# A change to a kernel

A Trainium2 kernel in raw Bass. Each change is traced through the code before it is run; then its result is given, and at the end why.

## The inputs

From the reference program:

~~~python
D_MODEL = 1024
BATCH = 1
SEQ = 512
DEPTH = 2
CHUNK = 64
EPS = 1e-6
HEAD_DIM = 64
ATTN_WIDTH = D_MODEL // 2
ATTN_HEADS = ATTN_WIDTH // HEAD_DIM
ROPE_DIM = HEAD_DIM // 4
ROPE_THETA = 500000.0
IDX_HEADS = 4
IDX_DIM = 64
IDX_SCALE = (IDX_DIM ** -0.5) * (IDX_HEADS ** -0.5)
TOPK_MAX = 256
QBLOCK = 64
CONV_WIDTH = D_MODEL // 2
CONV_GROUPS = 8
CONV_K = 3
N_BRANCH = 2
MLP_HIDDEN = 4 * D_MODEL
PROJ_SIZES = (ATTN_WIDTH, ATTN_WIDTH, ATTN_WIDTH, IDX_HEADS * IDX_DIM, IDX_DIM, IDX_HEADS,
              CONV_WIDTH, CONV_WIDTH, CONV_WIDTH, N_BRANCH * D_MODEL)
IN_COLS = sum(PROJ_SIZES)
DEPTH_2 = 1
ATTN_WIDTH_2 = D_MODEL // 2
ATTN_HEAD_DIM = 64
N_ATTN_HEADS = ATTN_WIDTH_2 // ATTN_HEAD_DIM
MLSTM_WIDTH = D_MODEL - ATTN_WIDTH_2
N_MLSTM_HEADS = 4
MLSTM_HEAD_DIM = MLSTM_WIDTH // N_MLSTM_HEADS
MLSTM_CHUNK = 64
CONV_WIDTH_2 = 4
DILATED_PATTERNS = ((128, 1), (512, 4), (2048, 16))
ATTN_BLOCK = 128
ATTN_SCALE = ATTN_HEAD_DIM ** -0.5
N_MOD = 6
def setup_inputs(seed=0):
    out = dict(first_inputs(seed))
    for name, value in second_inputs(seed + 1).items():
        if name != "x":
            out[name + "_2"] = value
    return out
def setup_inputs(seed=0):
    import zlib
    import numpy as np
    out = dict(_drawn_inputs(seed))
    spreads = {}
    factors = {'g_mix_2': 5.21,
     'b_conv_2': 64.0,
     'b_igate_2': 64.0,
     'q_norm_g_2': 8.0,
     'k_norm_g_2': 8.0,
     'mlstm_norm_g_2': 22.047,
     'g_ffn_2': 11.193}
    for name, (base, spread) in spreads.items():
        noise = np.random.default_rng([zlib.crc32(name.encode()), seed]).standard_normal(out[name].shape)
        drawn = base * np.exp(spread * noise) if base else spread * noise
        out[name] = __import__('jax').numpy.asarray(drawn.astype(out[name].dtype))
    for name, factor in factors.items():
        out[name] = (out[name] * factor).astype(out[name].dtype)
    return out
~~~

## The kernel

This version passes the check below. Parts that the changes do not touch are left out, as marked.

~~~python
import numpy as np
from contextlib import ExitStack
import concourse.bass as bass
from concourse import mybir
F32 = mybir.dt.float32
F32R = mybir.dt.float32r
ALU = mybir.AluOpType
ACT = mybir.ActivationFunctionType
AX_X = mybir.AxisListType.X
P = 128
S = 512
D = 1024
KT = D // P
LAYERS = 2
HEADS, HD = 8, 64
IDX_HEADS = 4
TOPK = min(256, S // 4)
ATT = HEADS * HD
AT = ATT // P
TT = S // P
MH = 4
CHUNKS = 4
D_FF = 2816
FF_TILES = [8, 8, 6]
EPS = 1e-6
# ... lines 26 to 28 left out
BLK = 2048
B_IQ, B_IK, B_Q, B_K, B_V, B_CONV, B_YCONV, B_G1, B_G0, B_YATT, B_MIX, B_MLP = 0, 1, 2, 4, 6, 8, 14, 16, 20, 24, 26, 30
LAYER_BLOCKS = B_MLP + 8 * CHUNKS
C_QA, C_KA, C_VA, C_IF, C_QM, C_KM, C_VM, C_OG, C_OUT, C_FF = 0, 2, 4, 6, 7, 9, 11, 13, 15, 19
HEAD2_SLOT = 2 * C_IF
SECOND_BLOCKS = C_FF + sum(n + 4 for n in FF_TILES)
BLOCKS = LAYERS * LAYER_BLOCKS + SECOND_BLOCKS
def first_tile(j):
    return 2 * j + 2 * min(max(j - B_YCONV, 0), 2) + 2 * min(max(j - B_YATT, 0), 2)
LAYER_TILES = first_tile(LAYER_BLOCKS)
TRI = [0, 128, 384, 768, 1280]
TRT = [0, 512, 896, 1152, 1280]
# ... lines 41 to 47 stand in the diff
SP_GMIX, SP_GFFN, SP_GFIN, SP_BCONV, SP_WCONV, SP_QG, SP_KG, SP_MG, SP_BADA, SP_C, SP_BI, SP_BF, SP_G0, SP_N = (
    0, 8, 16, 24, 32, 64, 65, 66, 70, 118, 126, 127, 128, 136)
def nth(layer, per_layer, k, step=1):
    return layer * (per_layer * step) + k * step + step
def two_blocks(nc, weights, ada, consts, rope, tri_bias, mult_bias, tri_mask, layer_params, params, x_in, selectors, out):
    with ExitStack() as ctx:
        def sb(name, shape, dt=F32, scope=ctx):
            return scope.enter_context(nc.sbuf_tensor(name, shape, dt))
        x = sb("x", [P, KT, S])
        a_hi = sb("a_hi", [P, KT, S], F32R)
        a_lo = sb("a_lo", [P, KT, S], F32R)
        w_raw = sb("w_raw", [P, 2, BLK])
        w_hi = sb("w_hi", [P, 2, BLK], F32R)
        w_lo = sb("w_lo", [P, 2, BLK], F32R)
        v = sb("v", [P, TT, ATT])
        y_hi = sb("y_hi", [P, AT, S], F32R)
        y_lo = sb("y_lo", [P, AT, S], F32R)
        yc = sb("yc", [P, KT, S])
        g = sb("g", [P, KT, S])
        bias = sb("bias", [P, TRI[TT]])
        cs_rope = sb("cs_rope", [P, 2, S])
        cs_tok = sb("cs_tok", [P, 2, S])
        kc = sb("kc", [P, K_N])
        rms = sb("rms", [P, S])
        rms_col = sb("rms_col", [P, 3 * TT])
        lp = sb("lp", [P, LP_N])
        sp = sb("sp", [P, SP_N])
        mod = sb("mod", [P, 48])
        gs = sb("gs", [P, 2 * KT])
        cs = sb("cs", [P, KT])
        iw = sb("iw", [P, TT, IDX_HEADS])
        top = sb("top", [P, 8])
        peak = sb("peak", [P, 4 * TT])
# ... lines 81 to 87 stand in the diff
        k = sb("k", [P, AT, S], F32, one)
        iq = sb("iq", [P, 2, S], F32, one)
        ik = sb("ik", [P, 1, S], F32, one)
        pr = sb("pr", [P, TRI[TT]], F32, one)
        pt = sb("pt", [P, TRT[TT]], F32, one)
        one.close()
        two = ExitStack()
        b_hi = sb("b_hi", [P, KT, S], F32R, two)
        b_lo = sb("b_lo", [P, KT, S], F32R, two)
        two.close()
        one.enter_context(nc.sbuf_tensor("region_1", [P, 2 * KT * S], F32))
        ctx.enter_context(one)
        ps = [ctx.enter_context(nc.psum_tensor(f"ps{b}", [P, S], F32)) for b in range(8)]
        def sem(name):
            return ctx.enter_context(nc.semaphore(name))
# ... lines 103 to 107 left out
        w_lo_ready = sem("w_lo_ready")
        tile_done = sem("tile_done")
# ... lines 110 to 183 left out
        m_gap = sem("m_gap")
        m_decay = sem("m_decay")
        m_probs = sem("m_probs")
        m_num = sem("m_num")
        m_sq = sem("m_sq")
        m_ss = sem("m_ss")
        m_ms = sem("m_ms")
        m_root = sem("m_root")
        m_spread = sem("m_spread")
        m_turned = sem("m_turned")
        m_out = sem("m_out")
        m_hi = sem("m_hi")
        m_split = sem("m_split")
# ... lines 197 to 200 left out
        def wcols(t, slot, deep, kt, c0, n):
            return t[:, slot, :].rearrange("p (k c) -> p k c", k=deep)[:, kt, c0:c0 + n]
        rot_m, ident, ones, half = (kc[:, c:c + P] for c in (K_ROT, K_ID, K_ONES, K_HALF))
        acc = yc[:, KT - 1, :]
        nms, nroot, ntmp = g[:, 2, :], g[:, 3, :], g[:, 6, :]
        ada_w = v
        ada_p = yc[:, 0:4, :].rearrange("p a b -> p (a b)")
        ada_s = yc[:, 4, 0:256]
        mq, mk, mv = yc[:, 4:8, :], g[:, 0:4, :], yc[:, 0:4, :]
        og = [iq[:, 0, :], iq[:, 1, :], ik[:, 0, :], cs_rope[:, 0, :]]
        tri = cs_rope[:, 1, 0:P]
        sel = cs_tok[0:MH, 0, :]
# ... lines 213 to 218 stand in the diff
        def _(sync):
            sync.dma_start(w_raw[:, 0, :], weights[0]).then_inc(w_loaded[0], 16)
            for e in range(2):
                sync.dma_start(x[:, 4 * e:4 * e + 4, :], x_in[4 * e * P:4 * (e + 1) * P].rearrange("(n p) t -> p n t", p=P)
                               ).then_inc(x_loaded[e], 16)
            sync.dma_start(w_raw[:, 1, :], weights[1]).then_inc(w_loaded[1], 16)
            with sync.Fori(1, BLOCKS // 2) as pair:
                for s in range(2):
                    sync.wait_ge(w_lo_ready, pair * 2 + (s - 1))
                    sync.dma_start(w_raw[:, s, :], weights[bass.ds(pair * 2 + s, 1)].rearrange("a p n -> p (a n)")
                                   ).then_inc(w_loaded[s], 16)
            sync.wait_ge(w_lo_ready, BLOCKS - 2)
# ... lines 231 to 236 left out
        def _(pool):
            def split(n, s):
                pool.wait_ge(w_hi_ready, n + 1)
                nc.gpsimd.tensor_tensor(w_lo[:, s, :], w_raw[:, s, :], f32(w_hi[:, s, :]), ALU.subtract
                                        ).then_inc(w_lo_ready, 1)
# ... lines 242 to 246 left out
        def _(pe):
            def product(o, s, deep, depth, c0, m, hi, lo, ready=None):
                for kt in range(depth):
                    if ready is not None:
                        ready(kt)
                    wh, wl = wcols(w_hi, s, deep, kt, c0, m), wcols(w_lo, s, deep, kt, c0, m)
                    nc.tensor.matmul(o, wh, hi(kt), start=kt == 0, stop=False)
                    nc.tensor.matmul(o, wh, lo(kt), start=False, stop=False)
                    last = nc.tensor.matmul(o, wl, hi(kt), start=False, stop=kt == depth - 1)
                last.then_inc(tile_done, 1)
            def tile(L, t, s, deep, c0, hi, lo, m=P, depth=None, ready=None):
                pe.wait_ge(bank_free[t % 4], nth(L, LAYER_TILES // 4, t // 4))
                product(ps[t % 4][0:m, :], s, deep, depth or deep, c0, m,
                        lambda kt: hi[:, kt, :], lambda kt: lo[:, kt, :], ready)
            def tile_pair(o, s, src, ready):
                for kt in range(KT):
                    ready(kt)
                    for u in range(2):
                        wh, wl = wcols(w_hi, s, KT, kt, u * P, P), wcols(w_lo, s, KT, kt, u * P, P)
                        nc.tensor.matmul(o[u], wh, src[0][:, kt, :], start=kt == 0, stop=False)
                        nc.tensor.matmul(o[u], wh, src[1][:, kt, :], start=False, stop=False)
                        last = nc.tensor.matmul(o[u], wl, src[0][:, kt, :], start=False, stop=kt == KT - 1)
                        if kt == KT - 1:
                            last.then_inc(tile_done, 1)
            def token_tile(L, t, s, parts, c0, n):
                pe.wait_ge(bank_free[t % 4], nth(L, LAYER_TILES // 4, t // 4))
                for tt, col in parts:
                    o = ps[t % 4][:, col:col + n]
                    for kt in range(KT):
                        ah, al = (m[:, kt, tt * P:(tt + 1) * P] for m in (a_hi, a_lo))
                        wh, wl = wcols(w_hi, s, KT, kt, c0, n), wcols(w_lo, s, KT, kt, c0, n)
                        nc.tensor.matmul(o, ah, wh, start=kt == 0, stop=False)
                        nc.tensor.matmul(o, ah, wl, start=False, stop=False)
                        last = nc.tensor.matmul(o, al, wh, start=False, stop=kt == KT - 1)
                last.then_inc(tile_done, 1)
# ... lines 282 to 298 left out
            def transposes(L, h):
                pe.wait_ge(probs_ready, nth(L, HEADS, h))
# ... lines 301 to 305 left out
            def values(L, h):
                pe.wait_ge(pt_ready, nth(L, HEADS, h))
                if h > 0:
                    pe.wait_ge(head_copied, nth(L, HEADS, h - 1))
# ... lines 310 to 314 left out
            def beside(L, s):
# ... lines 316 to 338 left out
                h, part = divmod(s - HEAD_SLOT, 3)
# ... lines 340 to 350 left out
            with pe.Fori(0, LAYERS) as L:
                for j in range(B_MLP):
                    s, t = j % 2, first_tile(j)
                    pe.wait_ge(w_lo_ready, nth(L, LAYER_BLOCKS, j))
# ... lines 355 to 363 left out
                    elif B_YCONV <= j < B_G1 or B_YATT <= j < B_MIX:
                        if j == B_YCONV:
                            pe.wait_ge(cy_split, nth(L, AT, AT - 1))
                        if j == B_YATT:
                            pe.wait_ge(y_split, nth(L, AT, AT - 1))
# ... lines 369 to 372 left out
                    else:
                        src = (b_hi, b_lo) if j >= B_MIX else (a_hi, a_lo)
                        if j == B_IQ:
                            for u in range(2):
                                pe.wait_ge(bank_free[u], nth(L, LAYER_TILES // 4, 0))
                            tile_pair((ps[0][:, :], ps[1][:, :]), s, src,
                                      lambda kt: pe.wait_ge(x_split, nth(L, 2 * KT, kt)))
# ... lines 380 to 382 left out
                        for u in range(2):
                            ready = None
                            if j == B_MIX and u == 0:
                                def ready(kt):
                                    pe.wait_ge(merged_split, nth(L, KT, kt))
# ... lines 388 to 390 left out
                def chunk(c, first):
                    for b in range(8):
                        pe.wait_ge(w_lo_ready, nth(L, LAYER_BLOCKS, c * 8 + (B_MLP + b)))
                        if first and b == 0:
                            for u in range(2):
                                pe.wait_ge(bank_free[u], nth(L, LAYER_TILES // 4, first_tile(B_MLP) // 4))
                            tile_pair((ps[0][:, :], ps[1][:, :]), 0, (a_hi, a_lo),
                                      lambda kt: pe.wait_ge(x_split, nth(L, 2 * KT, KT + kt)))
                            sum_squares(L, 1)
                            continue
                        for u in range(2):
# ... lines 402 to 405 left out
                            if n == 8:
                                def ready(kt):
                                    pe.wait_ge(h_split, nth(L, 8 * CHUNKS, c * 8 + kt))
# ... lines 409 to 434 left out
            def start_pair(t, s, base):
                for u in range(2):
                    pe.wait_ge(bank_free[(t + u) % 4], nth(L, LAYER_TILES // 4, (t + u) // 4))
                tile_pair((ps[t % 4][:, :], ps[t % 4 + 1][:, :]), s, (a_hi, a_lo),
                          lambda kt: pe.wait_ge(xm_split, base + kt + 1))
            def qk_sums(r):
                pe.wait_ge(qn_sq, r + 1)
                if r == AT:
                    pe.wait_ge(qn_ms, 1)
                c = 8 * (r % AT)
# ... lines 445 to 448 left out
            def qk_turn(r):
# ... lines 450 to 452 left out
                for tt in range(TT):
                    last = nc.tensor.transpose(ps[4 + r % 2][:, tt * P:(tt + 1) * P],
                                               g[:, 2 + r % AT, tt * P:(tt + 1) * P], ident)
                last.then_inc(qn_turned, 1)
            for j in range(C_OUT):
                s, t = j % 2, 2 * j
                pe.wait_ge(w_lo_ready, nth(L, LAYER_BLOCKS, j))
                if j == 0:
                    start_pair(0, 0, 0)
                for u in range(2):
                    if C_VA <= j < C_IF or C_VM <= j < C_OG:
                        token_tile(L, t + u, s, [(2 * u, 0), (2 * u + 1, 256)], 0, 256)
                    elif j == C_IF:
                        tile(L, t + u, s, KT, u * MH, a_hi, a_lo, m=MH)
                    elif j > 0:
                        tile(L, t + u, s, KT, u * P, a_hi, a_lo)
                    if 1 <= t + u <= 8:
                        qk_sums(t + u - 1)
                    for first in (AT + 1, 2 * AT + 1):
                        if t + u - first in (0, 1):
                            for e in range(2):
                                qk_turn(first - AT - 1 + 2 * (t + u - first) + e)
                    h, part = divmod(t + u - HEAD2_SLOT, 2)
                    if part == 1 and 0 <= h < HEADS:
                        transposes(L, h)
                    if part == 0 and 1 <= h <= HEADS:
# ... lines 479 to 481 left out
                    if part == 0 and 0 <= h < HEADS:
                        if h == 0:
                            pe.wait_ge(qk_normed, 2 * AT)
# ... lines 485 to 487 left out
            for e, rows in enumerate((row_a, row_e)):
                for tt in range(TT):
                    c = MH * (TT * e + tt)
                    last = nc.tensor.transpose(ps[4][:, c:c + MH], rows[:, tt * P:(tt + 1) * P], ident[0:MH, 0:MH])
            last.then_inc(a_turned, 1)
            def m_start(h):
                if h > 0:
                    pe.wait_ge(m_gap, h)
                nc.tensor.matmul(ps[7][:, :], sel[:, h * P:(h + 1) * P], row_g, start=True, stop=True).then_inc(m_bc, 1)
                if h > 0:
                    pe.wait_ge(m_probs, h)
                for i in range(TT):
# ... lines 500 to 510 stand in the diff
            pe.wait_ge(head_copied, nth(L, HEADS, HEADS - 1))
            pe.wait_ge(a_cols, 1)
            pe.wait_ge(mc_silu, 2 * MH)
            pe.wait_ge(mv_ready, 1)
            m_start(0)
# ... lines 516 to 544 stand in the diff
                    pe.wait_ge(bank_free[t % 4], nth(L, LAYER_TILES // 4, t // 4))
                    product(ps[t % 4][:, :], j % 2, KT, KT, u * P, P,
                            lambda kt: y_hi[:, kt, :] if kt < AT else a_hi[:, kt - AT, :],
                            lambda kt: y_lo[:, kt, :] if kt < AT else a_lo[:, kt - AT, :])
            sum_squares(L, 2)
            turn_rms(L, 2)
            j, hid = C_FF, 0
            for nt in FF_TILES:
                for b in range(nt):
                    pe.wait_ge(w_lo_ready, nth(L, LAYER_BLOCKS, j))
                    if j == C_FF:
# ... lines 556 to 558 left out
                    for u in range(2):
                        tile(L, 2 * j + u, j % 2, KT, u * P, a_hi, a_lo)
                    j += 1
                for b in range(4):
                    pe.wait_ge(w_lo_ready, nth(L, LAYER_BLOCKS, j))
                    for u in range(2):
                        ready = None
                        if b + u == 0:
                            def ready(kt):
                                pe.wait_ge(h_split, nth(L, 8 * CHUNKS, hid + kt))
# ... lines 569 to 572 left out
        def _(act):
            def w_split(L, n, at=0):
                act.wait_ge(w_loaded[n % 2], nth(L, LAYER_BLOCKS // 2, at * 4 + n // 2, 16))
                nc.scalar.activation(w_hi[:, n % 2, :], w_raw[:, n % 2, :], ACT.Copy).then_inc(w_hi_ready, 1)
            def x_parts(n, gain):
                nc.scalar.activation(a_hi[:, n, :], x[:, n, :], ACT.Copy, scale=gain).then_inc(x_hi, 1)
                nc.scalar.activation(g[:, n % 2, :], x[:, n, :], ACT.Square).then_inc(x_sq, 1)
            def root(L, which):
                act.wait_ge(ms_ready, nth(L, 2, which))
                nc.scalar.activation(rms_col[:, 8:12], rms_col[:, 4:8], ACT.Sqrt).then_inc(root_ready, 1)
            def exps(L, h):
                act.wait_ge(masked, nth(L, HEADS, h))
                for i in range(TT):
                    nc.scalar.activation(pr[:, TRI[i]:TRI[i + 1]], pr[:, TRI[i]:TRI[i + 1]], ACT.Exp,
                                         bias=peak[:, 4 + i:5 + i], accum_out=peak[:, 8 + i:9 + i])
                act.drain().then_inc(exps_done, 1)
            def turned(L, h):
                act.wait_ge(probs_turned, nth(L, HEADS, h))
                nc.scalar.activation(pt[:, TRT[0]:TRT[1]], ps[4][:, :], ACT.Copy)
                nc.scalar.activation(pt[:, TRT[1]:TRT[2]], ps[5][:, 0:384], ACT.Copy)
                nc.scalar.activation(pt[:, TRT[3]:TRT[4]], ps[5][:, 384:512], ACT.Copy)
                nc.scalar.activation(pt[:, TRT[2]:TRT[3]], ps[6][:, 0:256], ACT.Copy)
                act.drain().then_inc(pt_ready, 1)
            def head_out(L, h):
                act.wait_ge(head_done, nth(L, HEADS, h))
                rows = slice(HD * (h % 2), HD * (h % 2) + HD)
                nc.scalar.activation(q[rows, h // 2, :], ps[7][rows, :], ACT.Copy).then_inc(head_copied, 1)
            def y_high(L, i):
                act.wait_ge(head_copied, nth(L, HEADS, 2 * i + 1))
                nc.scalar.activation(y_hi[:, i, :], q[:, i, :], ACT.Copy).then_inc(y_hi_ready, 1)
            act.dma_start(sp[:, :], params).then_inc(params_loaded, 16)
            act.wait_ge(params_loaded, 16)
            nc.scalar.activation(cs[:, :], sp[:, SP_C:SP_C + KT], ACT.Silu).then_inc(c_silu, 1)
# ... lines 606 to 615 left out
            def beside(L, s, t):
                b = t % 4
                if s in ROPE_SLOT:
# ... lines 619 to 621 left out
                    nc.scalar.activation(g[:, 4 + r % 2, :], ps[b][:, :], ACT.Copy).then_inc(raw_ready, 1)
# ... lines 623 to 638 left out
                if 2 * B_CONV <= s < 2 * B_YCONV and (s - 2 * B_CONV) % 6 >= 4:
                    i = 2 * ((s - 2 * B_CONV) // 6) + s % 2
                    act.wait_ge(cy_ready, nth(L, AT, i))
                    nc.scalar.activation(y_hi[:, i, :], g[:, 6 + s % 2, :], ACT.Copy).then_inc(cy_hi, 1)
                h, part = divmod(s - HEAD_SLOT, 3)
# ... lines 644 to 651 left out
                if 2 * B_G1 <= s < 2 * B_YATT:
                    i = s - 2 * B_G1
                    act.wait_ge(gate_ready, nth(L, 2 * KT, i))
                    nc.scalar.activation(g[:, i % 8, :], g[:, i % 8, :], ACT.Tanh, scale=0.5).then_inc(gate_tanh, 1)
            with act.Fori(0, LAYERS) as L:
                for j in range(B_MLP):
                    t0, t1 = first_tile(j), first_tile(j + 1)
                    for t in range(t0, t1):
                        act.wait_ge(tile_done, nth(L, LAYER_TILES, t))
# ... lines 661 to 672 left out
                        elif j < B_MIX:
                            n = t - first_tile(B_YATT)
                            act.wait_ge(merged_ready, nth(L, KT, n))
                            nc.scalar.activation(b_hi[:, n, :], g[:, n, :], ACT.Copy, scale=0.5).then_inc(merged_hi, 1)
# ... lines 677 to 683 left out
                def chunk(c, last):
                    for n in range(16):
                        act.wait_ge(tile_done, nth(L, LAYER_TILES, c * 16 + (first_tile(B_MLP) + n)))
# ... lines 687 to 693 left out
                        if n < 8:
                            act.wait_ge(h_ready, nth(L, 8 * CHUNKS, c * 8 + n))
                            nc.scalar.activation(b_hi[:, n, :], g[:, 6 + n % 2, :], ACT.Copy).then_inc(h_hi, 1)
# ... lines 697 to 707 left out
            for n in range(KT):
                act.wait_ge(x_ready, nth(L, 2 * KT, n))
                nc.scalar.activation(g[:, n, :], x[:, n, :], ACT.Square).then_inc(x_sq, 1)
            root(L, 1)
            def modulated(base, shift):
                for n in range(KT):
                    act.wait_ge(xm_ready, base + n + 1)
                    nc.scalar.activation(a_hi[:, n, :], g[:, 4 + n % 2, :], ACT.Identity,
                                         bias=mod[:, shift + n:shift + n + 1]).then_inc(xm_hi, 1)
            modulated(0, 0)
            def silu_tanh(i):
                act.wait_ge(mc_ready, i + 1)
                if i > 0:
                    act.wait_ge(mc_silu, i)
                nc.scalar.activation(mt[:, :], g[:, 4 + i % 2, :], ACT.Tanh, scale=0.5
                                     ).then_inc(mc_tanh, 1)
            for j in range(C_OUT):
                for u in range(2):
                    t = 2 * j + u
                    b = t % 4
                    act.wait_ge(tile_done, nth(L, LAYER_TILES, t))
                    if u:
                        w_split(L, j + 2)
                    if j < C_VA:
                        if t >= 2:
                            act.wait_ge(qn_ss, t - 1)
                        dst = q[:, t, :] if t < AT else k[:, t - AT, :]
                        nc.scalar.activation(dst, ps[b][:, :], ACT.Copy)
                        nc.scalar.activation(g[:, t % 2, :], ps[b][:, :], ACT.Square).then_inc(qn_sq, 1)
                        act.drain().then_inc(bank_free[b], 1)
                    if t in (AT, 2 * AT):
                        act.wait_ge(qn_ms, t // AT)
                        nc.scalar.activation(qcol[:, 1, :], qcol[:, 0, :], ACT.Sqrt).then_inc(qn_root, 1)
                    if C_VA <= j < C_IF or C_VM <= j < C_OG:
                        first = C_VA if j < C_IF else C_VM
                        dst, col = (v, mv)[first == C_VM], (j - first) * 256
                        for e in range(2):
                            last = nc.scalar.activation(dst[:, 2 * u + e, col:col + 256],
                                                        ps[b][:, 256 * e:256 * e + 256], ACT.Copy)
                        last.then_inc(bank_free[b], 1)
                        if t == 2 * first + 3:
                            act.drain().then_inc((v2_ready, mv_ready)[first == C_VM], 1)
                    if C_QM <= j < C_VM:
                        i = t - 2 * C_QM
                        if i >= 2:
                            act.wait_ge(mc_silu, i - 1)
# ... lines 754 to 760 stand in the diff
                        if i == MH - 1:
                            act.drain().then_inc(og_ready, 1)
                    if t == 2 * C_IF + 1:
                        act.wait_ge(f_ready, 1)
                        nc.scalar.activation(row_e, row_b, ACT.Abs)
                        act.drain()
# ... lines 767 to 803 stand in the diff
                    act.wait_ge(tile_done, nth(L, LAYER_TILES, t))
                    if u:
                        w_split(L, j + 2)
                    n = t - 2 * C_OUT
                    act.wait_ge(x_ready, nth(L, 2 * KT, KT + n))
                    nc.scalar.activation(g[:, n % 2, :], x[:, n, :], ACT.Square).then_inc(x_sq, 1)
            root(L, 2)
            modulated(KT, 3 * KT)
            j, hid = C_FF, 0
            for nt in FF_TILES:
                for b in range(nt + 4):
                    for u in range(2):
                        act.wait_ge(tile_done, nth(L, LAYER_TILES, 2 * j + u))
# ... lines 817 to 825 left out
                        elif b < nt:
                            n = hid + b - 1 + u
                            act.wait_ge(h_ready, nth(L, 8 * CHUNKS, n))
                            nc.scalar.activation(b_hi[:, n - hid, :], g[:, 6 + u, :], ACT.Copy).then_inc(h_hi, 1)
# ... lines 830 to 832 left out
        def _(dve):
            def tt(out_, a, b_, op):
                return nc.vector.tensor_tensor(out_, a, b_, op)
            def take(L, t, out_, scale):
                dve.wait_ge(tile_done, nth(L, LAYER_TILES, t))
                tt(out_, ps[t % 4][:, :], scale, ALU.mult).then_inc(bank_free[t % 4], 1)
            def refine(y, root_, mean, tmp, out_sem=None):
                nc.vector.reciprocal(y, root_)
                dve.drain()
                tt(tmp, y, y, ALU.mult)
                dve.drain()
                tt(tmp, tmp, mean, ALU.mult)
                dve.drain()
                nc.vector.tensor_scalar(tmp, tmp, -0.5, 1.5, ALU.mult, ALU.add)
                dve.drain()
                last = tt(y, y, tmp, ALU.mult)
                if out_sem is not None:
                    last.then_inc(out_sem, 1)
            def norm(L, which):
                dve.wait_ge(ss_done, nth(L, 2, which))
                nc.vector.tensor_scalar(rms_col[:, 4:8], ps[6][:, 0:TT], 1.0 / D, EPS, ALU.mult, ALU.add
                                        ).then_inc(ms_ready, 1)
                dve.wait_ge(root_ready, nth(L, 2, which))
                refine(rms_col[:, 0:4], rms_col[:, 8:12], rms_col[:, 4:8], rms_col[:, 8:12])
                dve.drain()
                nc.vector.tensor_copy(g[:, 2, :].rearrange("p (t c) -> p t c", t=TT),
                                      rms_col[:, 0:TT].unsqueeze(2).to_broadcast([P, TT, P])).then_inc(rms_spread, 1)
# ... lines 860 to 898 left out
            def mask_scores(L, h, scale):
                dve.wait_ge(scores_done, nth(L, HEADS, h))
# ... lines 901 to 907 left out
            def normalise(L, h):
                dve.wait_ge(exps_done, nth(L, HEADS, h))
                nc.vector.reciprocal(peak[:, 12:16], peak[:, 8:12])
                dve.drain()
                for i in range(TT):
                    last = nc.vector.tensor_scalar(pr[:, TRI[i]:TRI[i + 1]], pr[:, TRI[i]:TRI[i + 1]],
                                                   peak[:, 12 + i:13 + i], None, ALU.mult)
                dve.drain().then_inc(probs_ready, 1)
            def y_low(L, i):
                dve.wait_ge(y_hi_ready, nth(L, AT, i))
                tt(y_lo[:, i, :], q[:, i, :], f32(y_hi[:, i, :]), ALU.subtract).then_inc(y_split, 1)
# ... lines 919 to 924 left out
            def convolve(L, s):
# ... lines 926 to 942 left out
                else:
# ... lines 944 to 946 left out
                    dve.wait_ge(cy_hi, nth(L, AT, i))
                    tt(y_lo[:, i, :], first, f32(y_hi[:, i, :]), ALU.subtract).then_inc(cy_split, 1)
                    dve.drain()
            def beside(L, s, t):
# ... lines 951 to 955 left out
                for r, rs in enumerate(ROPE_SLOT):
                    if s == rs + 1:
# ... lines 958 to 964 left out
                        tt(dst, dst, g[:, 7, :], ALU.add).then_inc(roped, 1)
                if s == 3:
                    dve.wait_ge(tile_done, nth(L, LAYER_TILES, 3))
# ... lines 968 to 1004 left out
                if 2 * B_G1 <= s < 2 * B_YATT:
# ... lines 1006 to 1008 left out
                    dve.wait_ge(tile_done, nth(L, LAYER_TILES, t))
                    tt(g[:, i % 8, :], ps[t % 4][:, :], rms[:, :], ALU.mult).then_inc(bank_free[t % 4], 1)
                    dve.drain().then_inc(gate_ready, 1)
                h, part = divmod(s - HEAD_SLOT, 3)
# ... lines 1013 to 1018 left out
            with dve.Fori(0, LAYERS) as L:
# ... lines 1020 to 1027 left out
                for n in range(KT):
                    t = first_tile(B_YATT) + n
                    dve.wait_ge(gate_tanh, nth(L, 2 * KT, KT + n))
                    dve.wait_ge(tile_done, nth(L, LAYER_TILES, t))
# ... lines 1032 to 1034 left out
                    tt(g[:, n, :], g[:, n, :], yc[:, n, :], ALU.add).then_inc(merged_ready, 1)
# ... lines 1036 to 1043 left out
                for n in range(KT):
                    t = first_tile(B_MIX) + n
                    dve.wait_ge(tile_done, nth(L, LAYER_TILES, t))
# ... lines 1047 to 1051 left out
                def chunk(c, last_chunk):
# ... lines 1053 to 1056 left out
                    for n in range(8):
                        dve.wait_ge(tile_done, nth(L, LAYER_TILES, c * 16 + (first_tile(B_MLP) + n)))
# ... lines 1059 to 1066 left out
                    for n in range(8, 16):
                        dve.wait_ge(tile_done, nth(L, LAYER_TILES, c * 16 + (first_tile(B_MLP) + n)))
# ... lines 1069 to 1072 left out
                        if n % 2 == 0 and p < 3:
                            dve.drain()
                            dve.wait_ge(ada_loaded, nth(L, 12, c * 3 + p, 16))
                            tt(ada_p.rearrange("p (k n) -> p k n", k=KT),
                               ada_w[:, :, :].rearrange("p a (b n) -> p (a b) n", b=2),
                               cs[:, :].unsqueeze(2).to_broadcast([P, KT, 256]), ALU.mult).then_inc(ada_used, 1)
# ... lines 1079 to 1081 left out
                            nc.vector.tensor_reduce(out=ada_s, in_=ada_p.rearrange("p (k n) -> p n k", k=KT),
                                                    axis=AX_X, op=ALU.add).then_inc(ada_summed, 1)
# ... lines 1084 to 1103 left out
            def modulated(base, e, shift):
                def xm_low(n):
                    dve.wait_ge(xm_hi, base + n + 1)
                    nc.vector.scalar_tensor_tensor(a_lo[:, n, :], g[:, 4 + n % 2, :], mod[:, shift + n:shift + n + 1],
                                                   f32(a_hi[:, n, :]), ALU.add, ALU.subtract).then_inc(xm_split, 1)
# ... lines 1109 to 1116 left out
            def qk_columns(e):
                dve.wait_ge(qn_ss, AT * (e + 1))
                nc.vector.tensor_scalar(qcol[:, 0, :], ps[6][:, 0:32], 1.0 / HD, EPS, ALU.mult, ALU.add).then_inc(qn_ms, 1)
                dve.wait_ge(qn_root, e + 1)
                refine(qcol[:, 2, :], qcol[:, 1, :], qcol[:, 0, :], qcol[:, 1, :])
                dve.drain()
                for r in range(AT):
                    nc.vector.tensor_copy(g[:, 2 + r, :].rearrange("p (t c) -> p t c", t=2 * TT),
                                          qcol[:, 2, 8 * r:8 * r + 8].unsqueeze(2).to_broadcast([P, 2 * TT, HD])
                                          ).then_inc(qn_spread, 1)
            def qk_norm(r):
                dst, gain = (q[:, r, :], SP_QG) if r < AT else (k[:, r - AT, :], SP_KG)
                dve.wait_ge(qn_turned, r + 1)
                nc.vector.scalar_tensor_tensor(dst, dst, sp[:, gain:gain + 1], ps[4 + r % 2][:, :], ALU.mult, ALU.mult
                                               ).then_inc(qk_normed, 1)
            for j in range(C_OUT):
                for u in range(2):
                    t = 2 * j + u
                    b = t % 4
                    if t in (AT, 2 * AT):
                        qk_columns(t // AT - 1)
                    for first in (AT + 1, 2 * AT + 1):
                        if t - first in (0, 1):
                            for e in range(2):
                                qk_norm(first - AT - 1 + 2 * (t - first) + e)
                            dve.drain()
                    if j == C_IF:
                        dve.wait_ge(tile_done, nth(L, LAYER_TILES, t))
                        row, col = (row_b, SP_BF) if u else (row_a, SP_BI)
                        nc.vector.tensor_scalar(row, ps[b][0:MH, :], sp[0:MH, col:col + 1], None, ALU.add
                                                ).then_inc(bank_free[b], 1)
                        dve.drain().then_inc(f_ready, 1) if u else dve.drain()
                    if t == 2 * C_IF + 2:
# ... lines 1150 to 1154 left out
                        nc.vector.tensor_tensor_scan(row_b, row_e, row_g, 0.0, ALU.mult, ALU.add)
# ... lines 1156 to 1160 left out
                        tt(row_b, row_b, row_g, ALU.add).then_inc(m_rows, 1)
                    h, part = divmod(t - HEAD2_SLOT, 2)
                    if part == 0 and 0 <= h < HEADS:
                        if h == 0:
                            dve.wait_ge(second_loaded, 48)
                        mask_scores(L, h, HD ** -0.5)
                    if C_QM <= j < C_VM:
                        i = t - 2 * C_QM
                        o = g[:, 4 + i % 2, :]
                        dve.wait_ge(mc_first, i + 1)
                        for back in (1, 2, 3):
                            w = SP_WCONV + 8 * (3 - back) + i
                            last = nc.vector.scalar_tensor_tensor(o[:, back:], ps[b][:, 0:S - back], sp[:, w:w + 1],
                                                                  o[:, back:], ALU.mult, ALU.add)
                            if back < 3:
# ... lines 1176 to 1187 stand in the diff
            nc.vector.tensor_copy(acol[:, :, :, :].rearrange("p e a b -> p (e a b)"), ps[4][:, 0:2 * TT * MH]
                                  ).then_inc(a_cols, 1)
            dve.drain()
            dve.wait_ge(og_ready, 1)
            def m_gaps(h):
                dve.wait_ge(m_bc, h + 1)
                for i in range(TT):
                    nc.vector.tensor_scalar(pr[:, TRT[i]:TRT[i + 1]], ps[7][:, i * P:], acol[:, 0, i, h:h + 1], 0.0,
# ... lines 1196 to 1204 stand in the diff
                dve.wait_ge(m_hi, h + 1)
                nc.vector.scalar_tensor_tensor(a_lo[:, h, :], num, 0.5, f32(a_hi[:, h, :]), ALU.mult, ALU.subtract
                                               ).then_inc(m_split, 1)
                dve.drain()
            m_gaps(0)
            for h in range(MH):
                dve.wait_ge(m_decay, h + 1)
                dve.wait_ge(m_scores, h + 1)
                for i in range(TT):
                    nc.vector.scalar_tensor_tensor(pt[:, TRT[i]:TRT[i + 1]], key_bank[i], 0.25 * P ** -0.5,
                                                   pr[:, TRT[i]:TRT[i + 1]], ALU.mult, ALU.mult)
                dve.drain()
                for i in range(TT):
                    d = pt[:, TRT[i]:TRT[i] + P]
                    tt(d, d, tri, ALU.mult)
# ... lines 1220 to 1244 stand in the diff
                nc.vector.scalar_tensor_tensor(x[:, n, :], ps[t % 4][:, :], mod[:, 2 * KT + n:2 * KT + n + 1],
                                               x[:, n, :], ALU.mult, ALU.add).then_inc(bank_free[t % 4], 1)
                dve.drain().then_inc(x_ready, 1)
                if n > 0:
                    squares(L, n - 1, 2 * KT + n - 1)
            squares(L, KT - 1, 3 * KT - 1)
            norm(L, 2)
            modulated(KT, 1, 3 * KT)
            j, hid = C_FF, 0
            for nt in FF_TILES:
# ... lines 1255 to 1258 left out
                for b in range(nt):
                    if b % 2:
                        for u in range(2):
                            t, n = 2 * j + u, hid + b - 1 + u
                            dve.wait_ge(tile_done, nth(L, LAYER_TILES, t))
# ... lines 1264 to 1270 left out
                for n in range(KT):
                    t = 2 * j + n
                    dve.wait_ge(tile_done, nth(L, LAYER_TILES, t))
                    last = nc.vector.scalar_tensor_tensor(x[:, n, :], ps[t % 4][:, :],
                                                          mod[:, 5 * KT + n:5 * KT + n + 1], x[:, n, :],
                                                          ALU.mult, ALU.add)
# ... lines 1277 to 1281 left out
def rope_constants():
# ... lines 1283 to 1285 left out
    c, s = np.ones((P, 2, S), np.float32), None
# ... lines 1287 to 1312 left out
def kernel(**inputs):
# ... lines 1314 to 1316 left out
    def blocks(w):
        depth, cols = w.shape
# ... lines 1319 to 1324 left out
    for l in range(LAYERS):
        w = a["w_in"][l]
        cut = np.split(w, np.cumsum([512, 512, 512, 256, 64, 4, 512, 512, 512, 1024]), axis=1)
        wq, wk, wv, wiq, wik, wiw, wb, wc, wh, wg0, wg1 = cut
# ... lines 1329 to 1348 left out
    def cols(vec):
# ... lines 1350 to 1388 left out
~~~

## The check

Each version is built for the chip and then run in the instruction-level simulator with its race detector on. The run must end, and the outputs must be finite and agree with the reference within bounds. A version can fail by a data race, a semaphore race, a deadlock, NaN or inf, wrong values, a read of memory that it has not written, or a refusal by the build. The simulator fills memory that was never written with NaN and refuses most reads of bytes that still belong to an earlier tile.

## Change 1, to the kernel above

~~~diff
--- before.py
+++ after.py
@@ -41,7 +41,7 @@
 ROPE_SLOT = [0, 1, 2, 4, 5, 6, 7, 8, 9, 10, 11]
 LOGIT_SLOT = 5
 TOPK_SLOT, TOPK_STEPS = 9, 4
-HEAD_SLOT = 21
+HEAD_SLOT = 22
 Y_SLOT = [33, 34, 40, 46]
 K_ROT, K_ID, K_ONES, K_HALF, K_N = 0, 128, 256, 384, 512
 LP_GMLP, LP_CONV, LP_GNEXT, LP_N = 0, 8, 20, 28
@@ -81,7 +81,7 @@
         nudge = sb("nudge", [P, 1])
         acol = sb("acol", [P, 2, TT, MH])
         qcol = sb("qcol", [P, 3, 32])
-        mcol = sb("mcol", [P, 4, TT])
+        mcol = sb("mcol", [P, 4, MH, TT])
         mt = sb("mt", [P, S])
         one = ExitStack()
         q = sb("q", [P, AT, S], F32, one)
@@ -213,6 +213,7 @@
         row_a, row_b, row_e, row_g = g[0:MH, 6, :], g[0:MH, 7, :], cs_tok[0:MH, 1, :], rms[0:MH, :]
         key_bank = (ps[4][:, :], ps[5][:, 0:384], ps[6][:, 0:256], ps[5][:, 384:512])
         query_bank = (ps[5][:, 384:512], ps[6][:, 0:256], ps[5][:, 0:384], ps[4][:, :])
+        m_cols = ps[6][:, 256:256 + 2 * MH * TT].rearrange("p (h e t) -> p h e t", h=MH, e=2)
         def f32(ap):
             return ap.bitcast(F32)
         @block.sync
@@ -500,11 +501,17 @@
                     last = nc.tensor.matmul(key_bank[i], mk[:, h, i * P:(i + 1) * P], mq[:, h, i * P:],
                                             start=True, stop=True)
                 last.then_inc(m_scores, 1)
+            def m_square_sums(h):
+                pe.wait_ge(m_sq, h + 1)
+                for tt in range(TT):
+                    last = nc.tensor.matmul(m_cols[:, h, 1, tt:tt + 1], k[:, h, tt * P:(tt + 1) * P],
+                                            ones[:, 0:1], start=True, stop=True)
+                last.then_inc(m_ss, 1)
             def m_turn(h):
                 pe.wait_ge(m_spread, h + 1)
                 for tt in range(TT):
-                    last = nc.tensor.transpose(ps[2 + h % 2][:, tt * P:(tt + 1) * P],
-                                               k[:, h % 2, tt * P:(tt + 1) * P], ident)
+                    last = nc.tensor.transpose(ps[4 + h][:, tt * P:(tt + 1) * P],
+                                               k[:, h, tt * P:(tt + 1) * P], ident)
                 last.then_inc(m_turned, 1)
             for b in range(4):
                 pe.wait_ge(bank_free[b], nth(L, LAYER_TILES // 4, (2 * C_OUT - b + 3) // 4))
@@ -516,29 +523,43 @@
             for h in range(MH):
                 pe.wait_ge(m_probs, h + 1)
                 if h >= 2:
-                    pe.wait_ge(m_split, h - 1)
+                    pe.wait_ge(m_sq, h - 1)
                 for i in range(TT):
                     nc.tensor.matmul(ps[h % 2][:, i * P:], mv[:, i, h * P:(h + 1) * P], pt[:, TRT[i]:TRT[i + 1]],
                                      start=i == 0, stop=i == TT - 1)
-                cols = ps[2 + h % 2]
                 for i in range(TT):
                     for e in range(i + 1):
-                        last = nc.tensor.matmul(cols[:, i:i + 1], pt[:, TRT[e] + (i - e) * P:TRT[e] + (i - e + 1) * P],
+                        last = nc.tensor.matmul(m_cols[:, h, 0, i:i + 1], pt[:, TRT[e] + (i - e) * P:TRT[e] + (i - e + 1) * P],
                                                 ones[:, 0:1], start=e == 0, stop=e == i)
                 last.then_inc(m_num, 1)
                 if h + 1 < MH:
                     m_start(h + 1)
-                pe.wait_ge(m_sq, h + 1)
-                for tt in range(TT):
-                    last = nc.tensor.matmul(cols[:, TT + tt:TT + tt + 1], g[:, 6 + h % 2, tt * P:(tt + 1) * P],
-                                            ones[:, 0:1], start=True, stop=True)
-                last.then_inc(m_ss, 1)
                 if h > 0:
-                    m_turn(h - 1)
-            m_turn(MH - 1)
-            pe.wait_ge(m_split, MH - 1 + 1)
+                    m_square_sums(h - 1)
+            m_square_sums(MH - 1)
             pe.wait_ge(y_split, nth(L, AT, AT - 1))
-            for j in range(C_OUT, C_FF):
+            for kt in range(KT):
+                for j in (C_OUT, C_OUT + 1):
+                    if kt == 0:
+                        pe.wait_ge(w_lo_ready, nth(L, LAYER_BLOCKS, j))
+                    if kt == 0 and j > C_OUT:
+                        pe.wait_ge(m_sq, MH)
+                    if kt >= AT:
+                        pe.wait_ge(m_split, kt - AT + 1)
+                    hi, lo = (m[:, kt % AT, :] for m in ((y_hi, y_lo) if kt < AT else (a_hi, a_lo)))
+                    for u in range(2):
+                        t = 2 * j + u
+                        o, s = ps[t % 4][:, :], j % 2
+                        wh, wl = wcols(w_hi, s, KT, kt, u * P, P), wcols(w_lo, s, KT, kt, u * P, P)
+                        nc.tensor.matmul(o, wh, hi, start=kt == 0, stop=False)
+                        nc.tensor.matmul(o, wh, lo, start=False, stop=False)
+                        last = nc.tensor.matmul(o, wl, hi, start=False, stop=kt == KT - 1)
+                        if kt == KT - 1:
+                            last.then_inc(tile_done, 1)
+                if kt == 1:
+                    for h in range(MH):
+                        m_turn(h)
+            for j in range(C_OUT + 2, C_FF):
                 pe.wait_ge(w_lo_ready, nth(L, LAYER_BLOCKS, j))
                 for u in range(2):
                     t = 2 * j + u
@@ -754,7 +775,11 @@
                         nc.scalar.activation(g[:, 4 + i % 2, :], ps[b][:, :], ACT.Identity,
                                              scale=sp[:, SP_WCONV + 24 + i:SP_WCONV + 25 + i],
                                              bias=sp[:, SP_BCONV + i:SP_BCONV + i + 1]).then_inc(mc_first, 1)
-                        silu_tanh(i)
+                    h, part = divmod(t - HEAD2_SLOT, 2)
+                    if part == 0 and 0 <= h < HEADS:
+                        exps(L, h)
+                    if C_QM <= j < C_VM:
+                        silu_tanh(t - 2 * C_QM)
                     if C_OG <= j:
                         i = t - 2 * C_OG
                         nc.scalar.activation(og[i], ps[b][:, :], ACT.Tanh, scale=0.5).then_inc(bank_free[b], 1)
@@ -767,37 +792,30 @@
                         nc.scalar.activation(row_e, row_e, ACT.Exp, scale=-1.0)
                         act.drain()
                         nc.scalar.activation(row_e, row_e, ACT.Ln, bias=1.0).then_inc(f_log, 1)
-                    h, part = divmod(t - HEAD2_SLOT, 2)
                     if part == 1 and 0 <= h < HEADS:
                         turned(L, h)
                     if part == 0 and 1 <= h <= HEADS:
                         head_out(L, h - 1)
                         if h % 2 == 0:
                             y_high(L, h // 2 - 1)
-                    if part == 0 and 0 <= h < HEADS:
-                        exps(L, h)
             act.wait_ge(m_rows, 1)
             act.wait_ge(mc_silu, 2 * MH)
             nc.scalar.activation(row_e, row_b, ACT.Exp, scale=-1.0).then_inc(m_exp, 1)
             def m_high(h):
                 act.wait_ge(m_out, h + 1)
-                nc.scalar.activation(a_hi[:, h, :], g[:, 4 + h % 2, :], ACT.Copy, scale=0.5).then_inc(m_hi, 1)
-            act.wait_ge(m_gap, 1)
-            nc.scalar.activation(pr[:, :], pr[:, :], ACT.Exp, scale=-1.0).then_inc(m_decay, 1)
+                nc.scalar.activation(a_hi[:, h, :], g[:, 4 + h, :], ACT.Copy, scale=0.5).then_inc(m_hi, 1)
+            for h in range(MH + 1):
+                if h < MH:
+                    act.wait_ge(m_gap, h + 1)
+                    nc.scalar.activation(pr[:, :], pr[:, :], ACT.Exp, scale=-1.0).then_inc(m_decay, 1)
+                if h > 0:
+                    act.wait_ge(m_num, h)
+                    nc.scalar.activation(g[:, 3 + h, :], ps[(h - 1) % 2][:, :], ACT.Copy)
+                    nc.scalar.activation(k[:, h - 1, :], ps[(h - 1) % 2][:, :], ACT.Square).then_inc(m_sq, 1)
+            act.wait_ge(m_ms, 1)
+            nc.scalar.activation(mcol[:, 2, :, :], mcol[:, 1, :, :], ACT.Sqrt).then_inc(m_root, 1)
             for h in range(MH):
-                act.wait_ge(m_num, h + 1)
-                if h >= 2:
-                    act.wait_ge(m_split, h - 1)
-                nc.scalar.activation(g[:, 4 + h % 2, :], ps[h % 2][:, :], ACT.Copy)
-                nc.scalar.activation(g[:, 6 + h % 2, :], ps[h % 2][:, :], ACT.Square).then_inc(m_sq, 1)
-                if h + 1 < MH:
-                    act.wait_ge(m_gap, h + 2)
-                    nc.scalar.activation(pr[:, :], pr[:, :], ACT.Exp, scale=-1.0).then_inc(m_decay, 1)
-                act.wait_ge(m_ms, h + 1)
-                nc.scalar.activation(mcol[:, 2, :], mcol[:, 1, :], ACT.Sqrt).then_inc(m_root, 1)
-                if h > 0:
-                    m_high(h - 1)
-            m_high(MH - 1)
+                m_high(h)
             for j in range(C_OUT, C_FF):
                 for u in range(2):
                     t = 2 * j + u
@@ -1176,12 +1194,13 @@
                                 dve.drain()
                         last.then_inc(bank_free[b], 1)
                         dve.drain().then_inc(mc_ready, 1)
+                    if part == 0 and 0 <= h < HEADS:
+                        normalise(L, h)
+                    if C_QM <= j < C_VM:
                         dve.wait_ge(mc_tanh, i + 1)
                         dst = mq[:, i, :] if i < MH else mk[:, i - MH, :]
                         nc.vector.scalar_tensor_tensor(dst, mt[:, :], 1.0, o, ALU.add, ALU.mult
                                                        ).then_inc(mc_silu, 1)
-                    if part == 0 and h >= 0 and 0 <= h < HEADS:
-                        normalise(L, h)
                     if part == 0 and 2 <= h <= HEADS and h % 2 == 0:
                         y_low(L, h // 2 - 1)
             dve.wait_ge(a_turned, 1)
@@ -1196,9 +1215,9 @@
                                             ALU.subtract, ALU.max)
                 dve.drain().then_inc(m_gap, 1)
             def m_finish(h):
-                num = g[:, 4 + h % 2, :]
+                num = g[:, 4 + h, :]
                 dve.wait_ge(m_turned, h + 1)
-                nc.vector.scalar_tensor_tensor(num, num, sp[:, SP_MG + h:SP_MG + h + 1], ps[2 + h % 2][:, :],
+                nc.vector.scalar_tensor_tensor(num, num, sp[:, SP_MG + h:SP_MG + h + 1], ps[4 + h][:, :],
                                                ALU.mult, ALU.mult)
                 dve.drain()
                 nc.vector.scalar_tensor_tensor(num, og[h], 1.0, num, ALU.add, ALU.mult).then_inc(m_out, 1)
@@ -1220,25 +1239,25 @@
                 dve.drain().then_inc(m_probs, 1)
                 if h + 1 < MH:
                     m_gaps(h + 1)
-                cols, den, ms = ps[2 + h % 2], mcol[:, 0, :], mcol[:, 1, :]
-                dve.wait_ge(m_ss, h + 1)
-                nc.vector.tensor_scalar(ms, cols[:, 0:TT], -1.0, None, ALU.mult)
-                dve.drain()
-                tt(den, ms, cols[:, 0:TT], ALU.max)
-                dve.drain()
-                tt(den, den, acol[:, 1, :, h], ALU.max)
-                dve.drain()
-                nc.vector.scalar_tensor_tensor(den, den, EPS, den, ALU.mult, ALU.mult)
-                dve.drain()
-                nc.vector.scalar_tensor_tensor(ms, cols[:, TT:2 * TT], 1.0 / P, den, ALU.mult, ALU.add).then_inc(m_ms, 1)
-                dve.wait_ge(m_root, h + 1)
-                refine(mcol[:, 3, :], mcol[:, 2, :], ms, mcol[:, 2, :])
-                dve.drain()
-                nc.vector.tensor_copy(k[:, h % 2, :].rearrange("p (t c) -> p t c", t=TT),
-                                      mcol[:, 3, :].unsqueeze(2).to_broadcast([P, TT, P])).then_inc(m_spread, 1)
-                if h > 0:
-                    m_finish(h - 1)
-            m_finish(MH - 1)
+            den, ms = mcol[:, 0, :, :], mcol[:, 1, :, :]
+            dve.wait_ge(m_ss, MH)
+            nc.vector.tensor_scalar(ms, m_cols[:, :, 0, :], -1.0, None, ALU.mult)
+            dve.drain()
+            tt(den, ms, m_cols[:, :, 0, :], ALU.max)
+            dve.drain()
+            tt(den, den, acol[:, 1, :, :].rearrange("p t h -> p h t"), ALU.max)
+            dve.drain()
+            nc.vector.scalar_tensor_tensor(den, den, EPS, den, ALU.mult, ALU.mult)
+            dve.drain()
+            nc.vector.scalar_tensor_tensor(ms, m_cols[:, :, 1, :], 1.0 / P, den, ALU.mult, ALU.add).then_inc(m_ms, 1)
+            dve.wait_ge(m_root, 1)
+            refine(mcol[:, 3, :, :], mcol[:, 2, :, :], ms, mcol[:, 2, :, :])
+            dve.drain()
+            for h in range(MH):
+                nc.vector.tensor_copy(k[:, h, :].rearrange("p (t c) -> p t c", t=TT),
+                                      mcol[:, 3, h, :].unsqueeze(2).to_broadcast([P, TT, P])).then_inc(m_spread, 1)
+            for h in range(MH):
+                m_finish(h)
             for n in range(KT):
                 t = 2 * C_OUT + n
                 dve.wait_ge(tile_done, nth(L, LAYER_TILES, t))
~~~

### Trace

1. Hunks, in order.
   - `HEAD_SLOT` goes from 21 to 22.
   - `mcol` grows to [P,4,4,4].
   - `m_cols` names `ps[6]` columns 256:288.
   - PE: `m_square_sums` reads `k[:, h]` and writes `m_cols`. `m_turn` goes to `ps[4+h]`. The num loop waits on `m_sq`. Output blocks 15 and 16 are interleaved by kt.
   - ACT: `exps` precedes `silu_tanh`, and copy and square go to `g[4+h]` and `k[h]`. There is one sqrt.
   - DVE: `normalise` precedes the silu product, the column arithmetic is batched over heads, and `m_finish` runs last.

2. `HEAD_SLOT = 22`: do the first-layer heads still fit? Head h begins at slot 22+3h, so part 0 of h=4, 6 and 8 falls on 34, 40 and 46, the last three entries of `Y_SLOT`. The gate slots end at 2*`B_YATT`=48. If `y_high` stood before `head_out` inside one slot, ACT would wait on itself. Those lines (644 to 651) are left out. No fault is visible.

3. Space. `x`, `a_hi`, `a_lo`, `w_raw`, `w_hi`, `w_lo`, `yc` and `g` take 8×16 KiB. `v`, `y_hi` and `y_lo` take 24, `bias` 5, the two rope tables 8, and `kc`, `rms` and `mt` 6. The region takes 32. That is 203 KiB = 207872 bytes. The small tensors before the change are `rms_col` 48, `lp` 112, `sp` 544, `mod` 192, `gs` 64, `cs` 32, `iw` 64, `top` 32, `peak` 64, `nudge` 4, `acol` 128, `qcol` 384 and `mcol` 64, or 1732. With 192 more the sum is 209796, against about 212992 (the Trainium skill, SBUF, gives about 208 KiB usable). It fits.

4. Attention beside the convolution, at t=14 (h=1, i=0). DVE issues `mask_scores(1)`, the convolution with `mc_ready`, `normalise(1)`, then waits `mc_tanh`. ACT issues `mc_first`, `exps(1)`, `silu_tanh(0)`, then `head_out(0)`. `exps` needs `masked`, which DVE gives before its convolution, and `silu_tanh` needs `mc_ready`, which DVE gives before `normalise`. Could `masked(1)` need `head_copied` of head 0? `values` waits only for `head_copied` of h-1, so values(0) needs none. Lines 485 to 487 of the score code are left out. At t=20 the same order holds with head_copied(2) from t=18. No cycle appears in the printed lines.

5. Is `o` still valid when the product runs after `normalise`? `o` is g[4+i%2]. ACT rewrites that slot only after `mc_silu` i-1, and `normalise` touches only `pr` and `peak`. It holds.

6. Decay loop counts. ACT trip 0 waits m_gap 1 and gives m_decay 1. Trip 1 waits m_gap 2, gives m_decay 2, waits m_num 1 and gives m_sq 1. Trip 4 waits m_num 4 and gives m_sq 4. PE at h=2 waits m_probs 3 and m_sq 1 before rewriting `ps[0]`. At h=1, after `m_start(2)`, it waits m_sq 1, which needs m_gap 2, and that was given from m_bc 2 in `m_start(1)`. Every increment is reachable.

7. `pt`: DVE rewrites it for h+1 after `m_scores` h+2. PE issues that after the num matmuls of h, and the Trainium skill on TensorE says matmuls complete in program order. So the removed `m_ss` wait per head is covered here.

8. `g` and `k`. ACT writes g[4..7] after `m_num`. Rows `row_a` and `row_b` in g[6] and g[7] were last read before `a_turned` and `m_exp`, which precede m_start. k[h] is first squared after m_num, behind all attention matmuls in PE order. DVE writes the spread into k[h] only after `dve.wait_ge(m_ss, MH)`. All ordered.

9. Column arithmetic. `m_cols` is [P,4,2,4], so `m_cols[:, :, 0, :]` is [P,4,4]; `acol[:, 1]` rearranged is [P,h,t]. Each vector instruction has at most one PSUM input, the legal number. In `m_cols[:, h, 0, i]` the group e=0..i is contiguous on PE, so no other `start` clears its bits midway. A later `start` in bank 6 clears bits and not data, as the PSUM page says, so finished columns survive.

10. Bank 6 itself. `key_bank[2]` is `ps[6][:, 0:256]`, and `m_cols` is columns 256:288 of the same bank, all quadrants. The num sums of head h wait `m_probs` h+1, which follows the DVE reads of `key_bank` for h. That pair is ordered.

11. Are the square sums ordered too? PE at h=1 runs `m_start(2)`, whose last matmul gives `m_scores` 3, and then `m_square_sums(0)`, which waits only m_sq 1 and writes ps[6] columns 260..263. DVE at h=2 waits `m_decay` 3 and `m_scores` 3, then reads `key_bank[2]` out of ps[6]. `m_scores` 3 was given before the square sums. `m_decay` 3 comes from ACT trip 2 through m_gap 3, which needs m_bc 3, also issued before them. No wait of DVE before this read covers `m_ss` 1.

12. The other direction: does the square sum wait for DVE's read? Its only wait is `m_sq`, and m_sq 1 is given in ACT trip 1. The same pair recurs at PE h=2 (`m_square_sums(1)`) against DVE h=3. At h=3 no later key read exists. So PE writes and DVE reads one bank and quadrant with nothing ordering them. Before the change, these sums went to ps[2+h%2], apart from the key banks. The PSUM page says different bytes of one bank still collide.

13. Would they meet in time? Between `m_scores` 3 and the read stand four gap operations and an exponential; the four one-column matmuls are short. An overlap is unlikely, and m_sq 1 precedes m_decay 3 on ACT. So only an order-based, bank-wide detector objects.

14. `m_turn` banks. ps[4] to ps[7] are written after `m_spread`, which follows all DVE reads of keys, gaps and `m_cols`. `sum_squares(L, 2)` follows m_split 4, so m_finish(2)'s read of ps[6] is over.

15. Interleaved output. t=30..33 use banks 2,3,0,1. The earlier loop waits `(2*C_OUT - b + 3)//4` = 8,8,7,7 for b=0..3, matching t//4. Banks 0 and 1 wait m_sq 4. `tile_done` rises in order 30,31,32,33 at kt=7. Blocks 15 and 16 sit in slots 1 and 0, split by ACT at j=13 and j=14. `m_turn` comes at kt=1, before the first `m_split` wait at kt=4, so no cycle closes. `m_high` and `m_finish` alternate through m_out and m_hi with counts 1..4.

16. Weighing. Deadlock, values and space show no fault in the printed lines. The one fault found is the unordered access in bank 6, PE `m_square_sums(h-1)` against DVE's key read of h+1, present on every run as a missing order although the bytes are disjoint. The forecast is a bank conflict reported as a race, with real doubt, because the two are well apart in time.

Verdict before the run: it fails with a data race (chance of passing: 45 in 100).

### Result

The version failed with a data race.

~~~text
PsumBankConflict: PSUM bank conflict (core 0): DVE READ(ps6) and the earlier PE WRITE(ps6) both use PSUM bank 6, partitions 0-31, and nothing orders them: the earlier instruction is PE instruction #7921 and engine DVE is only synchronized with PE instructions through #7917.
Prior Instruction I-4694 :  PE Matmult out=[dt.float32@ps6_set+263:[[512, 128], [1, 1]]] in=[dt.float32@kc_set+256:[[512, 128], [1, 1]], dt.float32@k_set+384:[[2048, 128], [1, 128]]] start_tensor_calc=True stop_tensor_calc=True tile_size=(128, 128) tile_position=(0, 0)  update:S[m_ss]++1
Current Instruction I-10470 : DVE TensorScalarPtr out=[dt.float32@pt_set+896:[[1280, 128], [1, 256]]] in=[dt.float32@ps6_set:[[512, 128], [1, 256]], 0.02209708691207961, dt.float32@pr_set+896:[[1280, 128], [1, 256]]] op0=AluOpType.mult reverse0=False op1=AluOpType.mult reverse1=False apply_transpose=False is_tensor_scalar_addr=False is_scalar_tensor_tensor=True is_tensor_tensor_scan=False negate_second_output=False 
~~~

## Trying a fix

Steps 11 and 12 found this. PE #7921, the last square sum with `m_ss`, writes `ps6` column 263; DVE's `key_bank[2]` read is synchronized only through #7917, which gives `m_scores` 3. Issuing the sums before `m_start(h + 1)` makes existing waits order both directions.

~~~diff
--- before.py
+++ after.py
@@ -533,8 +533,8 @@
                                                 ones[:, 0:1], start=e == 0, stop=e == i)
                 last.then_inc(m_num, 1)
+                if h > 0:
+                    m_square_sums(h - 1)
                 if h + 1 < MH:
                     m_start(h + 1)
-                if h > 0:
-                    m_square_sums(h - 1)
             m_square_sums(MH - 1)
             pe.wait_ge(y_split, nth(L, AT, AT - 1))
~~~

At trip h the sums follow `m_probs` h+1, hence the key reads of h, and precede `m_scores` h+2, hence the reads of h+1. The new risk is a cycle: PE now waits `m_sq` h before `m_start(h + 1)`. That needs `m_num` h and `m_gap` h+1, whose `m_bc` h+1 came from `m_start(h)` one trip earlier, so none closes. The later column arithmetic and interleaved output remain unproven by the stopped run. Chance of passing: 88 in 100.

The patched version passed the check.

The run confirms that placing `m_square_sums(h - 1)` ahead of `m_start(h + 1)` removes the conflict and closes no cycle; the patched version was not run on a chip. It cures the fault with one move and keeps the rest of the change. It adds an order: `m_start(h + 1)` now waits for ACT's square of head h-1. A DVE wait on `m_ss` h-1 ahead of its key reads, from h=2, would also order the pair.

## Why change 1 failed

The rule is on the PSUM page: TensorE writes and VectorE reads in one bank and quadrant must be ordered, whichever columns they use. Before the change the square sums went to `ps[2 + h % 2]`, apart from the key banks, so no key read needed such an order.

On a chip the page gives `PSUM_COLLISION` and wrong reads if the two overlap, though the bytes differ. Two DVE key reads come first, so overlap may be rare; not run.

The trace in hindsight. The forecast was right. Steps 11 and 12 decided it.

Step 13 is false in "Between `m_scores` 3 and the read stand four gap operations and an exponential". Those depend on `m_bc` 3, which PE gives before the score matmuls, so they can be finished by `m_scores` 3. Only the i=0 and i=1 reads surely come between, and they leave less margin than the step claimed. Its last sentence, that only a detector objects, is false too: a chip raises the collision wherever the two accesses overlap.

The result settles step 16's doubt: the detector judges order and bank, not distance in time. Steps 2 and 4 rested partly on left-out lines. The patched version passed, so no second fault was hidden behind this one in the check.

To carry over. When small result columns move into a PSUM bank and quadrant that another engine still reads or writes in a loop, take each write and find a wait that orders it against that engine's accesses of later trips as well as earlier ones; disjoint columns do not help. A semaphore given just before the write covers nothing after it.
